# A change to a kernel

A Trainium2 kernel in raw Bass for eight cores. Each change is traced through the code before it is run; then its result is given, and at the end why.

## The inputs

From the reference program:

~~~python
D_MODEL = 1024
BATCH = 8
SEQ = 2048
DEPTH = 2
CHUNK = 64
N_MEM = 256
EPS = 1e-6
N_SUBLAYER_NORMS = 6
GDN_HEADS = 4
GDN_DK = 128
GDN_DV = 128
GDN_QK = GDN_HEADS * GDN_DK
GDN_VW = GDN_HEADS * GDN_DV
GDN_QKV = 2 * GDN_QK + GDN_VW
CONV_W = 4
MLA_HEADS = 4
MLA_Q_RANK = 256
MLA_KV_RANK = 256
MLA_NOPE = 128
MLA_ROPE = 64
MLA_V = 128
MLA_VW = MLA_HEADS * MLA_V
MLA_SCALE = (MLA_NOPE + MLA_ROPE) ** -0.5
ROPE_BASE = 10000.0
Q_BLOCK = 128
E_SECTIONS = (GDN_QKV, GDN_VW, GDN_HEADS, GDN_HEADS, MLA_Q_RANK, MLA_KV_RANK, MLA_ROPE)
E_IN = GDN_QKV + GDN_VW + 2 * GDN_HEADS + MLA_Q_RANK + MLA_KV_RANK + MLA_ROPE
E_MIX = GDN_VW + MLA_VW
LRU_WIDTH = D_MODEL
LRU_BLOCKS = 4
LRU_BW = LRU_WIDTH // LRU_BLOCKS
LRU_C = 8.0
XA_HEADS = 4
XA_HD = D_MODEL // XA_HEADS
D_FF = ((8 * D_MODEL + 3 * 256 - 1) // (3 * 256)) * 256
N_EVEN = (DEPTH + 1) // 2
N_ODD = DEPTH // 2
def setup_inputs(seed: int = 0) -> dict:
    key = jax.random.key(seed)
    ks = list(jax.random.split(key, 40))
    f32 = jnp.float32
    def nrm(shape, fan_in):
        return jax.random.normal(ks.pop(), shape, f32) * (fan_in ** -0.5)
    def gain(shape):
        return 1.0 + 0.05 * jax.random.normal(ks.pop(), shape, f32)
    def small(shape):
        return 0.01 * jax.random.normal(ks.pop(), shape, f32)
    x = jax.random.normal(ks.pop(), (BATCH, SEQ, D_MODEL), f32)
    mem = jax.random.normal(ks.pop(), (BATCH, N_MEM, D_MODEL), f32)
    offset = jax.random.randint(ks.pop(), (BATCH, 1), 0, 64, dtype=jnp.int32) * CHUNK
    positions = (offset + jnp.arange(SEQ, dtype=jnp.int32)[None, :]).astype(jnp.int32)
    e_a_log = jnp.log(jax.random.uniform(ks.pop(), (N_EVEN, GDN_HEADS), f32, 1.0, 16.0))
    dt = jnp.exp(jax.random.uniform(ks.pop(), (N_EVEN, GDN_HEADS), f32,
                                    math.log(1e-3), math.log(1e-1)))
    e_dt_bias = dt + jnp.log(-jnp.expm1(-dt))
    a0 = jax.random.uniform(ks.pop(), (N_ODD, LRU_WIDTH), f32, 0.9, 0.999)
    o_a_param = jnp.log(a0) - jnp.log1p(-a0)
    return {
        "x": x,
        "mem": mem,
        "positions": positions,
        "norm_gains": gain((DEPTH, N_SUBLAYER_NORMS, D_MODEL)),
        "mem_norm": gain((D_MODEL,)),
        "e_w_in": nrm((N_EVEN, D_MODEL, E_IN), D_MODEL),
        "e_conv_w": nrm((N_EVEN, CONV_W, GDN_QKV), CONV_W),
        "e_a_log": e_a_log,
        "e_dt_bias": e_dt_bias,
        "e_o_norm": gain((N_EVEN, GDN_DV)),
        "e_q_norm": gain((N_EVEN, MLA_Q_RANK)),
        "e_kv_norm": gain((N_EVEN, MLA_KV_RANK)),
        "e_w_uq": nrm((N_EVEN, MLA_Q_RANK, MLA_HEADS * (MLA_NOPE + MLA_ROPE)), MLA_Q_RANK),
        "e_w_ukv": nrm((N_EVEN, MLA_KV_RANK, MLA_HEADS * (MLA_NOPE + MLA_V)), MLA_KV_RANK),
        "e_w_out": nrm((N_EVEN, E_MIX, D_MODEL), E_MIX),
        "o_w_in": nrm((N_ODD, D_MODEL, 2 * LRU_WIDTH), D_MODEL),
        "o_conv_w": nrm((N_ODD, CONV_W, LRU_WIDTH), CONV_W),
        "o_conv_b": small((N_ODD, LRU_WIDTH)),
        "o_gate_a_w": nrm((N_ODD, LRU_BLOCKS, LRU_BW, LRU_BW), LRU_BW),
        "o_gate_a_b": small((N_ODD, LRU_WIDTH)),
        "o_gate_x_w": nrm((N_ODD, LRU_BLOCKS, LRU_BW, LRU_BW), LRU_BW),
        "o_gate_x_b": small((N_ODD, LRU_WIDTH)),
        "o_a_param": o_a_param,
        "o_w_out": nrm((N_ODD, LRU_WIDTH, D_MODEL), LRU_WIDTH),
        "xa_wq": nrm((DEPTH, D_MODEL, D_MODEL), D_MODEL),
        "xa_wkv": nrm((DEPTH, D_MODEL, 2 * D_MODEL), D_MODEL),
        "xa_wo": nrm((DEPTH, D_MODEL, D_MODEL), D_MODEL),
        "ffn_w_in": nrm((DEPTH, D_MODEL, 2 * D_FF), D_MODEL),
        "ffn_w_out": nrm((DEPTH, D_FF, D_MODEL), D_FF),
    }
~~~

## The kernel

This version passes the check below. Parts that the changes do not touch are left out, as marked.

~~~python
import numpy as np
import ml_dtypes
import concourse.bass as bass
import concourse.mybir as mybir
from concourse.bass_utils import run_bass_kernel_spmd
F32 = mybir.dt.float32
BF16 = mybir.dt.bfloat16
I32 = mybir.dt.int32
AF = mybir.ActivationFunctionType
ALU = mybir.AluOpType
AX = mybir.AxisListType
SIZE = {F32: 4, BF16: 2, I32: 4}
T = 2048
D = 1024
# ... lines 15 to 19 left out
SB_LO = 16512
# ... lines 21 to 24 left out
        self.sem = sem
# ... lines 26 to 28 left out
    def up(self, *event, by=1):
        self.n += by
        self.counts[event] = self.n
        return by
    def at(self, *event):
        return 1 if self.known is None else self.known[event]
# ... lines 35 to 46 left out
class Map:
    def __init__(self, nc, lo=SB_LO, hi=SB_HI, tag=""):
        self.nc = nc
        self.top = lo
        self.hi = hi
        self.tag = tag
        self.n = 0
    def tile(self, name, shape, dtype, parts=128):
        size = SIZE[dtype]
        for s in shape:
            size *= s
        off = (self.top + 63) // 64 * 64
        assert off + size <= self.hi, "SBUF is full at " + name
        self.top = off + size
        self.n += 1
        t = self.nc.alloc_sbuf_tensor_at("%s_%s%d" % (name, self.tag, self.n), [parts] + list(shape), dtype, offset=off)
        return t[tuple(slice(None) for _ in range(len(shape) + 1))]
# ... lines 64 to 80 left out
def lay_out(nc, plan):
    k = K()
    k.nc = nc
    k.S = Sems(nc, plan)
# ... lines 85 to 89 left out
    k.ps = nc.alloc_psum_tensor("ps", [128, 4096], F32)
# ... lines 91 to 104 left out
    k.ones_bf = m.tile("ones_bf", (128,), BF16)
# ... lines 106 to 113 left out
    core = m.top
# ... lines 115 to 123 left out
    mx = Map(nc, SB_LO, SB_LO + 65536, "f")
    k.hT = mx.tile("hT", (8, T), BF16)
    k.xs = [mx.tile("xs", (D,), F32) for _ in range(8)]
    mx = Map(nc, SB_LO + 32768, SB_LO + 65536, "w")
# ... lines 128 to 142 left out
    mx = Map(nc, SB_LO, SB_LO + 65536, "x")
    k.g_all, k.lnb, k.beta_all, k.gc_all, k.egc, k.egl, k.edec, k.bg, k.lrq, k.lrk, k.r1, k.col = [
        mx.tile(name, (16, 4), F32) for name in ("g_all", "lnb", "beta_all", "gc_all", "egc", "egl", "edec", "bg",
                                                 "lrq", "lrk", "r1", "col")]
    k.lr = mx.tile("lr", (16, 8), F32)
    k.alog = mx.tile("alog", (4,), F32)
    k.dtb = mx.tile("dtb", (4,), F32)
    k.on_col = mx.tile("on_col", (1,), F32)
    k.triu = mx.tile("triu", (128,), F32)
    k.ones_f = mx.tile("ones_f", (128,), F32)
    k.ident_f = mx.tile("ident_f", (128,), F32)
    k.maskA = mx.tile("maskA", (128,), F32)
    k.maskS = mx.tile("maskS", (128,), F32)
    k.same01 = mx.tile("same01", (128,), BF16)
    k.off01 = mx.tile("off01", (128,), BF16)
    k.ssn, k.rsn, k.mhalf = [mx.tile(name, (4,), F32) for name in ("ssn", "rsn", "mhalf")]
    k.gbT = k.junk.bitcast(F32)[0:64, 0:256].rearrange("p (w t) -> p w t", t=128)
    k.sqo, k.dtS = [k.gain[:, 512 * j:512 * j + 512].rearrange("p (h d) -> p h d", d=128) for j in range(2)]
    k.dtA = mx.tile("dtA", h4, F32)
    k.gR = [mx.tile("gR", (2, 4, 128), F32) for _ in range(3)]
    k.S_f = mx.tile("S_f", h4, F32)
    k.egcR = mx.tile("egcR", h4, F32)
    k.decA, k.decAb = [[mx.tile(name, h4, F32) for _ in range(2)] for name in ("decA", "decAb")]
    k.S_b, k.vnew, k.outa = [mx.tile(name, h4, BF16) for name in ("S_b", "vnew", "outa")]
    k.aqkT, k.kdec, k.vb = [
# ... lines 168 to 184 stand in the diff
    k.o1, k.o2 = [mx.tile("o", (T,), BF16) for _ in range(2)]
    m.top = mix
    k.PTm = [m.tile("PTm", (512,), BF16) for _ in range(8)]
    k.rec = m.tile("rec", (512,), F32)
    m.top = cossin
    k.e_wout = m.tile("e_wout", (8, D), BF16)
    m.top = mix + 10752
    k.e_tmp = [m.tile("tmp", (D,), F32)]
    m.top = core
    k.e_tmp.append(m.tile("tmp", (D,), F32))
    m.top = base
# ... lines 196 to 203 left out
    k.PT = [m.tile("PT", (8, 128), BF16) for _ in range(2)]
    k.mx = [m.tile("mx", (4,), F32) for _ in range(2)]
# ... lines 206 to 208 left out
    low = m.top
    assert m.top <= SB_HI // 64 * 64 - 4 * 16384
    m.top = SB_HI // 64 * 64 - 4 * 16384
# ... lines 212 to 217 left out
    for at in (mix, base + 57344 + 1024):
        m.top = at
        k.mem_nT.append(m.tile("mem_nT", (8, 256), BF16))
        k.kT.append(m.tile("kT", (8, 256), BF16))
    m.top = base
# ... lines 223 to 231 left out
    k.f_tmp.append(m.tile("tmp", (D,), F32))
    k.sgate = [k.f_tmp[0][:, 0:512], k.f_tmp[0][:, 512:1024]]
    m.top = base
# ... lines 235 to 253 left out
    m.top = lru
    k.o_tmp = [m.tile("tmp", (D,), F32) for _ in range(2)]
    return k
def bank(k, b, n=1):
    return k.ps[:, b * 512:(b + n) * 512]
# ... lines 259 to 266 left out
def stage_end(k, eng, who, st):
    eng.drain().then_inc(k.S("stage_end").sem, k.S("stage_end").up(who, st))
def stage_begin(k, eng, st):
    i = STAGES.index(st)
    if i > 0:
        eng.wait_ge(k.S("stage_end").sem, 5 * i)
def act_norm_sums(k, st, tiles):
    act, S = k.nc.scalar, k.S
# ... lines 275 to 282 left out
def act_norm_rstd(k, st, tiles):
    act, S = k.nc.scalar, k.S
# ... lines 285 to 288 left out
    act.activation(out=k.rs[:, a:b], in_=k.ss[:, a:b], func=AF.Ln, bias=float(D * EPS)).then_inc(
        r.sem, r.up(st, a, "ln"))
    act.wait_ge(r.sem, r.n)
    act.activation(out=k.rs[:, a:b], in_=k.rs[:, a:b], func=AF.Exp, scale=-0.5).then_inc(r.sem, r.up(st, a))
def act_norm_hT(k, st, tiles, hT, col0, banks):
    act, S = k.nc.scalar, k.S
# ... lines 295 to 300 left out
    dve, S = k.nc.vector, k.S
# ... lines 302 to 320 left out
    pe, S = k.nc.tensor, k.S
# ... lines 322 to 331 left out
def sp_gain(k, st, row):
    S = k.S
    k.nc.sync.dma_start(out=k.gain, in_=row.partition_broadcast(128)).then_inc(S("gain_in").sem, S("gain_in").up(st, by=16))
def dve_gain(k, st):
    S = k.S
# ... lines 337 to 339 left out
def act_post(k, st, t, py):
    act, S = k.nc.scalar, k.S
# ... lines 342 to 350 left out
    act.activation(out=k.rs2[:, t:t + 1], in_=k.ss2[:, t:t + 1], func=AF.Ln, bias=float(D * EPS)).then_inc(
        q.sem, q.up(st, t, "ln"))
    act.wait_ge(q.sem, q.n)
    act.activation(out=k.rs2[:, t:t + 1], in_=k.rs2[:, t:t + 1], func=AF.Exp, scale=-0.5).then_inc(
        r.sem, r.up(st, t))
def dve_post(k, st, i, t, py, tmp, tiles):
    dve, S = k.nc.vector, k.S
# ... lines 358 to 362 left out
def pool_post(k, st, i, t, tmp):
    pool, S = k.nc.gpsimd, k.S
    pool.wait_ge(S("dve_post").sem, S("dve_post").at(st, t))
    pool.tensor_tensor(out=k.x[:, t, :], in0=k.x[:, t, :], in1=tmp[i % 2], op=ALU.add).then_inc(
        S("pool_x").sem, S("pool_x").up(st, t))
def pe_out(k, st, src, wout, base):
    pe, S = k.nc.tensor, k.S
# ... lines 370 to 375 left out
        py = bank(k, base + 2 * (i % 2), 2)
# ... lines 377 to 383 left out
    pe, S = k.nc.tensor, k.S
# ... lines 385 to 389 left out
def act_out(k, st, base):
    act, S, l = k.nc.scalar, k.S, int(st[-1])
    a, sq, q = S("xa_act"), S("act_sumsq"), S("act_post_sq")
    for t in range(18):
        if t < 16:
            act_post(k, st, t, bank(k, base + 2 * (t % 2), 2))
        if t == 2:
# ... lines 397 to 403 left out
            act.activation(out=k.rsm, in_=k.ssm, func=AF.Ln, bias=float(D * EPS)).then_inc(a.sem, a.up(l, "memln"))
            act.wait_ge(a.sem, a.n)
            act.activation(out=k.rsm, in_=k.rsm, func=AF.Exp, scale=-0.5).then_inc(a.sem, a.up(l, "memrs"))
# ... lines 407 to 414 left out
    act, S = k.nc.scalar, k.S
# ... lines 416 to 429 left out
    dve, S = k.nc.vector, k.S
# ... lines 431 to 448 left out
def sp_front(k):
    sp, S, d = k.nc.sync, k.S, k.dram
    xv = d["x"].rearrange("(t p) d -> p t d", p=128)
    for t in range(16):
        if t == 1:
            sp_gain(k, "mla", d["norm_gains"][0, 0, :])
            sp.dma_start(out=k.ident, in_=d["ident_bf"]).then_inc(S("ident_in").sem, S("ident_in").up(by=16))
        if t == 3:
            sp.dma_start(out=k.posi, in_=d["positions"].partition_broadcast(128)).then_inc(
                S("pos_in").sem, S("pos_in").up("pos", by=16))
            sp.dma_start(out=k.invf, in_=d["inv_freq"]).then_inc(S("pos_in").sem, S("pos_in").up("all", by=16))
        if t == 6:
            for name, dst in (("ones_bf", k.ones_bf), ("rank_cols", k.rank_cols), ("conv_cols", k.conv_cols),
                              ("kmask_bf", k.ka[64:AUG, :])):
                sp.dma_start(out=dst, in_=d[name]).then_inc(
                    S("consts").sem, S("consts").up("all" if name == "kmask_bf" else name, by=16))
# ... lines 465 to 467 left out
        sp.dma_start(out=k.xs[t % 8], in_=xv[:, t, :]).then_inc(s.sem, s.up(t, by=16))
    stage_end(k, sp, "sp", "front")
def pool_front(k):
    pool, S, d = k.nc.gpsimd, k.S, k.dram
    w_in = d["e_w_in"][0].rearrange("(kc kp) n -> kp kc n", kp=128)
    g = S("front_pool")
    for name, dst, c0, c1 in (("wlat", k.wlat, 2056, 2568), ("wkr", k.wkr, 2568, 2632), ("wz", k.wz, 1536, 2048),
                              ("wab", k.wab, 2048, 2056)):
        pool.dma_start(out=dst, in_=w_in[:, :, c0:c1]).then_inc(S(name + "_in").sem, S(name + "_in").up(by=16))
# ... lines 477 to 481 left out
    for hf in range(2):
# ... lines 483 to 490 left out
        for c in range(12):
# ... lines 492 to 496 left out
            if hf == 0 and c == 8:
                pool.wait_ge(S("dve_h").sem, S("dve_h").at("front", 9))
                pool.dma_start(out=k.wz1, in_=w_in[:, :, 1536:2048]).then_inc(S("wz1_in").sem, S("wz1_in").up(by=16))
# ... lines 500 to 502 left out
def pool_group_load(k, n):
    pool, S = k.nc.gpsimd, k.S
# ... lines 505 to 508 left out
    pool.dma_start(out=k.wsl[n % 6], in_=k.dram["e_w_in"][0].rearrange("(kc kp) n -> kp kc n", kp=128)[
        :, :, c * 128:(c + 1) * 128]).then_inc(s.sem, s.up(n, by=16))
def pool_front_rstd(k, t):
    pool, S = k.nc.gpsimd, k.S
# ... lines 513 to 515 left out
    pool.tensor_scalar(out=col, in0=k.ss[:, t:t + 1], scalar1=float(D * EPS), scalar2=None, op0=ALU.add).then_inc(
# ... lines 517 to 520 left out
    pool, S = k.nc.gpsimd, k.S
# ... lines 522 to 530 left out
    pe, S = k.nc.tensor, k.S
# ... lines 532 to 589 left out
    pe, S = k.nc.tensor, k.S
# ... lines 591 to 605 left out
    pe, S = k.nc.tensor, k.S
# ... lines 607 to 618 left out
    pe, S = k.nc.tensor, k.S
# ... lines 620 to 630 left out
    pe, S = k.nc.tensor, k.S
# ... lines 632 to 646 left out
def pe_sums(k, hf, c):
    pe, S = k.nc.tensor, k.S
# ... lines 649 to 656 left out
    act, S = k.nc.scalar, k.S
# ... lines 658 to 690 left out
    act, S = k.nc.scalar, k.S
# ... lines 692 to 695 left out
    act, S = k.nc.scalar, k.S
# ... lines 697 to 703 left out
    act, S = k.nc.scalar, k.S
# ... lines 705 to 709 left out
    act, S = k.nc.scalar, k.S
# ... lines 711 to 717 left out
    act, S = k.nc.scalar, k.S
# ... lines 719 to 724 left out
            r.sem, r.up(tb, j, "ln"))
# ... lines 726 to 728 left out
    act, S = k.nc.scalar, k.S
# ... lines 730 to 732 left out
        before = (hf, c - 3) if c >= 3 else (0, 9 + c)
# ... lines 734 to 737 left out
    act, S = k.nc.scalar, k.S
# ... lines 739 to 745 left out
    dve, S = k.nc.vector, k.S
# ... lines 747 to 770 left out
    dve, S = k.nc.vector, k.S
# ... lines 772 to 778 left out
    dve, S = k.nc.vector, k.S
# ... lines 780 to 806 left out
    dve, S = k.nc.vector, k.S
# ... lines 808 to 828 left out
    dve, S = k.nc.vector, k.S
# ... lines 830 to 870 left out
    pe, S = k.nc.tensor, k.S
# ... lines 872 to 917 left out
    pe, S = k.nc.tensor, k.S
# ... lines 919 to 930 left out
    pe, S = k.nc.tensor, k.S
# ... lines 932 to 934 left out
    pe, S = k.nc.tensor, k.S
# ... lines 936 to 958 left out
    pe, S = k.nc.tensor, k.S
# ... lines 960 to 967 left out
    pe, S = k.nc.tensor, k.S
# ... lines 969 to 973 left out
    pe, S = k.nc.tensor, k.S
# ... lines 975 to 977 left out
    pe, S = k.nc.tensor, k.S
# ... lines 979 to 981 left out
        pe.wait_ge(a.sem, a.at(i - 1, "S"))
# ... lines 983 to 991 left out
    pe, S = k.nc.tensor, k.S
# ... lines 993 to 1003 left out
    pe, S = k.nc.tensor, k.S
    pe.wait_ge(S("gdn_dve").sem, S("gdn_dve").at(i, "outa"))
    turns(pe, bf4(k, 7, 0), k.outa, k.ident).then_inc(S("gdn_pe").sem, S("gdn_pe").up(i, "outT"))
def act_gdn(k):
    act, S = k.nc.scalar, k.S
# ... lines 1009 to 1012 left out
    act.activation(out=k.alog, in_=k.alog, func=AF.Exp).then_inc(a.sem, a.up("alog"))
    act.activation(out=k.lnb, in_=k.abraw[:, :, 4:8], func=AF.Exp, scale=-1.0).then_inc(a.sem, a.up("e-b"))
    act.activation(out=k.lr, in_=k.ssq, func=AF.Ln, bias=EPS).then_inc(a.sem, a.up("lr"))
    act.wait_ge(a.sem, a.at("e-b"))
    act.activation(out=k.lnb, in_=k.lnb, func=AF.Ln, bias=1.0).then_inc(a.sem, a.up("lnb"))
    act.wait_ge(v.sem, v.at("dt"))
    act.activation(out=k.g_all, in_=k.g_all, func=AF.Exp).then_inc(a.sem, a.up("ge"))
    act.wait_ge(a.sem, a.n)
    act.activation(out=k.g_all, in_=k.g_all, func=AF.Ln, bias=1.0).then_inc(a.sem, a.up("gl"))
    act.activation(out=k.beta_all, in_=k.lnb, func=AF.Exp, scale=-1.0).then_inc(a.sem, a.up("beta"))
    act.wait_ge(e.sem, e.at("sums"))
    act.activation(out=flat(k.egc), in_=bank(k, 6)[:, 0:64], func=AF.Exp).then_inc(a.sem, a.up("egc"))
    act.activation(out=flat(k.egl), in_=bank(k, 6)[:, 64:128], func=AF.Exp).then_inc(a.sem, a.up("egl"))
    act.wait_ge(v.sem, v.at("edec0"))
    act.activation(out=flat(k.edec), in_=flat(k.edec), func=AF.Exp).then_inc(a.sem, a.up("edec"))
    act.wait_ge(v.sem, v.at("bg0"))
    act.activation(out=flat(k.bg), in_=flat(k.bg), func=AF.Exp).then_inc(a.sem, a.up("bg"))
# ... lines 1030 to 1032 left out
def act_gdn_round(k, p):
    act, S = k.nc.scalar, k.S
# ... lines 1035 to 1053 left out
        act.wait_ge(v.sem, v.at(r, "S"))
        act.copy(out=k.S_b, in_=k.S_f).then_inc(a.sem, a.up(r, "S"))
# ... lines 1056 to 1068 left out
    if there(j):
# ... lines 1070 to 1072 left out
        act.activation(out=k.egcR, in_=k.gR[j % 3][:, 0, :, :], func=AF.Exp).then_inc(a.sem, a.up(j, "egcR"))
        act.wait_ge(e.sem, e.at(j, "W"))
        act.activation(out=k.wT[j % 2], in_=b4(k, chain(k, j)), func=AF.Copy, scale=-1.0).then_inc(
            a.sem, a.up(j, "W"))
    if there(r):
# ... lines 1078 to 1081 left out
        act.activation(out=k.mixT[:, 0:4, blk], in_=bf4(k, 7, 0), func=AF.Copy, scale=k.on_col[:, 0:1]).then_inc(
# ... lines 1083 to 1087 left out
    act, S = k.nc.scalar, k.S
# ... lines 1089 to 1100 left out
    act, S = k.nc.scalar, k.S
# ... lines 1102 to 1104 left out
    act, S = k.nc.scalar, k.S
# ... lines 1106 to 1111 left out
def dve_gdn(k):
    dve, S = k.nc.vector, k.S
# ... lines 1114 to 1120 left out
    dve.tensor_tensor(out=k.g_all, in0=k.abraw[:, :, 0:4], in1=k.dtb.unsqueeze(1).to_broadcast([128, 16, 4]),
                      op=ALU.add).then_inc(v.sem, v.up("dt"))
# ... lines 1123 to 1128 left out
    dve.tensor_scalar(out=k.lrq, in0=k.lr[:, :, 0:4], scalar1=-0.5, scalar2=-0.5 * float(np.log(128.0)), op0=ALU.mult,
                      op1=ALU.add).then_inc(v.sem, v.up("lrq"))
# ... lines 1131 to 1148 left out
    dve.tensor_tensor(out=k.bg, in0=k.r1, in1=k.gc_all, op=ALU.add).then_inc(v.sem, v.up("bg0"))
    dve.wait_ge(v.sem, v.at("edec1"))
    dve.tensor_tensor(out=k.edec, in0=k.edec, in1=k.lrk, op=ALU.add).then_inc(v.sem, v.up("edec0"))
# ... lines 1152 to 1156 left out
def dve_gdn_round(k, p):
    dve, S = k.nc.vector, k.S
# ... lines 1159 to 1193 left out
    if there(r):
        dve.wait_ge(e.sem, e.at(r, "dS"))
        dve.wait_ge(a.sem, a.at(r - 1, "S") if r else a.at("egl"))
# ... lines 1197 to 1199 left out
        ins.then_inc(v.sem, v.up(r, "S"))
# ... lines 1201 to 1203 left out
        dve.tensor_reduce(out=k.ssn, in_=k.sqo, axis=AX.X, op=ALU.add).then_inc(v.sem, v.up(r, "ssn"))
# ... lines 1205 to 1222 left out
def dve_Y(k, i, j):
    dve, S = k.nc.vector, k.S
# ... lines 1225 to 1228 left out
        dve.wait_ge(g.sem, g.at(i, "Y0"))
    else:
        dve.wait_ge(v.sem, v.at(i, "Y", j - 1))
    dve.tensor_tensor(out=Y[(j + 1) % 2], in0=b4(k, chain(k, i) + 2), in1=Y[j % 2], op=ALU.add).then_inc(
        v.sem, v.up(i, "Y", j))
# ... lines 1234 to 1239 stand in the diff
    for p in range(-1, 18):
        pool_gdn_round(k, p)
    stage_end(k, pool, "pool", "gdn")
def pool_gdn_round(k, p):
    pool, S = k.nc.gpsimd, k.S
# ... lines 1245 to 1255 left out
    if there(n):
        gR = k.gR[n % 3]
        pool.wait_ge(S("gR%d_in" % (n % 3)).sem, S("gR%d_in" % (n % 3)).at(n))
        for w, dt, mask, what in ((1, k.dtS, k.maskS, "dtS"), (0, k.dtA, k.maskA, "dtA")):
            if n:
                pool.wait_ge(a.sem, a.at(n - 1, "decAb" if w else "decA"))
            pool.tensor_tensor(out=dt, in0=gR[:, w], in1=bc_h(mask), op=ALU.add).then_inc(g.sem, g.up(n, what))
# ... lines 1263 to 1266 left out
    if there(r):
# ... lines 1268 to 1270 left out
        pool.tensor_scalar(out=k.rsn, in0=k.ssn, scalar1=1.0 / 128, scalar2=EPS, op0=ALU.mult, op1=ALU.add).then_inc(
# ... lines 1272 to 1281 left out
def sp_gdn(k):
    sp, S = k.nc.sync, k.S
# ... lines 1284 to 1286 left out
    for t, src in ((k.alog, d["e_a_log"][0]), (k.dtb, d["e_dt_bias"][0])):
        sp.dma_start(out=t, in_=src.partition_broadcast(128)).then_inc(
            S("gdn_consts").sem, S("gdn_consts").up("gates", by=16))
    for name, t in (("triu_f32", k.triu), ("ones_f32", k.ones_f), ("maskA_f32", k.maskA), ("maskS_f32", k.maskS),
                    ("ident_f32", k.ident_f), ("same01_bf", k.same01), ("off01_bf", k.off01)):
        sp.dma_start(out=t, in_=d[name]).then_inc(S("gdn_consts2").sem, S("gdn_consts2").up(name, by=16))
    sp.dma_start(out=k.on_col, in_=d["e_o_norm"][0].rearrange("(p o) -> p o", o=1)).then_inc(
        S("gdn_consts2").sem, S("gdn_consts2").up("all", by=16))
    sp.wait_ge(S("gdn_dve").sem, S("gdn_dve").at("gbT"))
    for w in range(2):
        sp.dma_start(out=k.gates[w], in_=k.gbT[:, w, :]).then_inc(S("gates_out").sem, S("gates_out").up(w, by=16))
    sp.wait_ge(S("gates_out").sem, 32)
    for i in range(16):
# ... lines 1300 to 1303 left out
        for w in range(2):
            sp.dma_start(out=k.gR[n][:, w, :, :], in_=k.gates[w, 4 * i:4 * i + 4, :].partition_broadcast(128)).then_inc(
                S("gR%d_in" % n).sem, S("gR%d_in" % n).up(i if w else (i, 0), by=16))
    stage_end(k, sp, "sp", "gdn")
AUG = 82
UNITS_A = [(h, g) for h in range(4) for g in range(4)]
def tops(u):
    g = UNITS_A[u][1]
    out = []
    for j in range(4):
        nk = (4 * g + j + 1) * 128
        out.append((j, 0, 0, min(nk, 1024)))
        if nk > 1024:
            out.append((j, 1, 1024, nk))
    return out
def turn(u, what):
    n = sum(len(tops(w)) + 1 for w in range(u))
# ... lines 1321 to 1330 left out
def share(u, kb):
    if u + 1 >= 16:
        return [], False
    steps = 4 * UNITS_A[u][1] + 4
    n = len(tops(u + 1))
    lo, hi = [min(n, x * n // (steps - 2)) for x in (kb, kb + 1)]
    return list(range(lo, hi)), kb == steps - 2
def nth(u, kb):
    return sum(4 * UNITS_A[w][1] + 4 for w in range(u)) + kb
def step_of(n):
    u = 0
    while n >= 4 * UNITS_A[u][1] + 4:
# ... lines 1343 to 1348 stand in the diff
    for h in range(4):
        sp.dma_start(out=k.qa[h][64:AUG, :], in_=d["qmask_bf"]).then_inc(S("qmask_in").sem, S("qmask_in").up(h, by=16))
    sp.wait_ge(S("pool_qrope").sem, S("pool_qrope").at(3, 1))
    r = S("qrope_in")
    for h in range(4):
        for j, o in enumerate((k.o1, k.o2)):
            sp.dma_start(out=k.qa[h][32 * j:32 * j + 32, :], in_=o[32 * h:32 * h + 32, :]).then_inc(
                r.sem, r.up(h, j, by=16))
# ... lines 1357 to 1372 stand in the diff
        pool.wait_ge(S("dve_qrope").sem, S("dve_qrope").at(tb, 1))
        pool.tensor_tensor(out=k.o1[:, tbs], in0=k.rot[0], in1=k.rot[1], op=ALU.subtract).then_inc(q.sem, q.up(tb, 0))
        pool.wait_ge(S("dve_qrope").sem, S("dve_qrope").at(tb, 3))
        pool.tensor_tensor(out=k.o2[:, tbs], in0=k.rot[2], in1=k.rot[3], op=ALU.add).then_inc(q.sem, q.up(tb, 1))
    w_o = d["e_w_out"][0].rearrange("(kc kp) n -> kp kc n", kp=128)
# ... lines 1378 to 1383 stand in the diff
    what, h, tb = PROJ[n]
    return (k.S("dve_v") if what == "v" else k.S("act_qk")), PROJ[n]
def pe_mla(k):
    pe, S = k.nc.tensor, k.S
    stage_begin(k, pe, "mla")
    pe.wait_ge(S("wu_in").sem, S("wu_in").at("ukv"))
    for tb in range(4):
# ... lines 1391 to 1393 left out
        for j in range(2):
            c0 = 512 + 128 * j
            mm(pe, bank(k, 2 * (tb % 2) + j), [(k.wuq[:, kc, c0:c0 + 128], k.c_qnT[:, kc, tbs]) for kc in range(2)]
               ).then_inc(S("pe_qrope").sem, S("pe_qrope").up(tb, j))
    for n, (what, h, tb) in enumerate(PROJ):
# ... lines 1399 to 1403 left out
        if what == "q":
            ins = mm(pe, pb, [(k.wuq[:, kc, h * 128:(h + 1) * 128], k.c_qnT[:, kc, tbs]) for kc in range(2)])
        elif what == "k":
            ins = mm(pe, pb, [(k.wukv[:, kc, h * 128:(h + 1) * 128], k.c_kvnT[:, kc, tbs]) for kc in range(2)])
        else:
            t = tb * 4 + h
            ins = mm(pe, pb, [(k.c_kvnT[:, kc, t * 128:(t + 1) * 128], k.wukv[:, kc, 512:1024]) for kc in range(2)])
        ins.then_inc(S("pe_proj").sem, S("pe_proj").up(what, h, tb))
    pe.wait_ge(S("act_qk").sem, S("act_qk").at("k", 3, 3))
    pe.wait_ge(S("dve_v").sem, S("dve_v").at("v", 3, 3))
    pe.wait_ge(S("qrope_in").sem, S("qrope_in").at(3, 1))
    pe.wait_ge(S("qmask_in").sem, S("qmask_in").at(3))
# ... lines 1416 to 1434 stand in the diff
        w, prior = turn_before(n)
        s = k.S("dve_top")
        k.nc.tensor.wait_ge(s.sem, s.at(w, prior))
def pe_top(k, u, what):
    pe, S = k.nc.tensor, k.S
    h, g = UNITS_A[u]
    j, _, c0, c1 = tops(u)[what]
# ... lines 1442 to 1444 left out
    for c in range(c0, c1, 512):
        ce = min(c + 512, c1)
        ins = mm(pe, out[:, c - c0:ce - c0], [(k.qn[h][:, blk], k.kn[h][:, c:ce]),
# ... lines 1448 to 1450 left out
    pe, S = k.nc.tensor, k.S
# ... lines 1452 to 1457 left out
def group_cols(u, kb):
    g = UNITS_A[u][1]
    q0 = max(0, kb - 4 * g) * 128
    return q0, slice(g * 512 + q0, (g + 1) * 512)
# ... lines 1462 to 1474 stand in the diff
def pe_pv(k, u, kb):
    pe, S = k.nc.tensor, k.S
    h, g = UNITS_A[u]
# ... lines 1478 to 1490 stand in the diff
    for what, h, tb in PROJ:
        if what == "v":
            continue
        act.wait_ge(S("pe_proj").sem, S("pe_proj").at(what, h, tb))
# ... lines 1495 to 1522 stand in the diff
    stage_begin(k, dve, "mla")
    dve.memset(k.mz, 0.0).then_inc(S("dve_neg").sem, S("dve_neg").up("zero"))
    q = S("dve_qrope")
    for tb in range(4):
# ... lines 1527 to 1531 left out
        for j, (x, table) in enumerate(((x1, k.cos), (x2, k.sin), (x1, k.sin), (x2, k.cos))):
            dve.tensor_tensor(out=k.rot[j], in0=x, in1=table[:, tbs], op=ALU.mult).then_inc(q.sem, q.up(tb, j))
    for n, (what, h, tb) in enumerate(PROJ):
        if what == "v":
            dve.wait_ge(S("pe_proj").sem, S("pe_proj").at(what, h, tb))
            dve.tensor_copy(out=k.Vm[:, tb * 4 + h, :], in_=bank(k, 4 + n % 4)).then_inc(
                S("dve_v").sem, S("dve_v").up(what, h, tb))
    for what in range(len(tops(0))):
        dve_top(k, 0, what)
    dve_row(k, 0)
    for u in range(16):
        for kb in range(4 * UNITS_A[u][1] + 4):
            tiles, row = share(u, kb)
            for what in tiles:
# ... lines 1546 to 1552 stand in the diff
    j, place, c0, c1 = tops(u)[what]
    dve.wait_ge(S("pe_top").sem, S("pe_top").at(u, what))
    if what == 0 and u:
        dve.wait_ge(S("dve_neg").sem, S("dve_neg").at(u - 1))
    dve.tensor_reduce(out=k.tops[:, place, j:j + 1], in_=bank(k, top_bank(u, what), 2)[:, 0:c1 - c0], axis=AX.X,
                      op=ALU.max).then_inc(S("dve_top").sem, S("dve_top").up(u, what))
def dve_row(k, u):
    dve, S = k.nc.vector, k.S
    h, g = UNITS_A[u]
# ... lines 1562 to 1575 left out
                             op1=ALU.subtract).then_inc(m.sem, m.up(u))
    dve.wait_ge(S("pe_top").sem, S("pe_top").at(u, -1))
    dve.tensor_copy(out=k.qa[h][64:66, g * 512:(g + 1) * 512], in_=bank(k, top_bank(u, -1))[64:66, :]).then_inc(
        t.sem, t.up(u, -1))
def dve_norm_out(k, u):
# ... lines 1581 to 1588 stand in the diff
    kv = d["xa_wkv"][l].rearrange("(kc kp) n -> kp kc n", kp=128)
    for name, t, src in (("xwk", k.xwk, kv[:, :, 0:D]),
                         ("xwqT", k.xwqT, d["xa_wqT"][l].rearrange("(c p) n -> p c n", p=128)),
                         ("xwv", k.xwv, kv[:, :, D:2 * D])):
        s = S(name + "_in")
        pool.dma_start(out=t, in_=src).then_inc(s.sem, s.up(l, by=16))
def pool_xa_last_weight(k, l):
    pool, S, d = k.nc.gpsimd, k.S, k.dram
    pool.wait_ge(S("xa_pe").sem, S("xa_pe").at(l, "memT", 1))
    pool.dma_start(out=k.xwo, in_=d["xa_wo"][l].rearrange("(c p) n -> p c n", p=128)).then_inc(
        S("xwo_in").sem, S("xwo_in").up(l, by=16))
def pool_xa(k, l):
    pool, S, d = k.nc.gpsimd, k.S, k.dram
    st = "xa%d" % l
    g = S("pool_post")
    for t in range(16):
        col = k.rs2[:, t:t + 1]
        pool.wait_ge(S("act_post_sq").sem, S("act_post_sq").at(st, t))
        pool.tensor_scalar(out=col, in0=k.ss2[:, t:t + 1], scalar1=float(D * EPS), scalar2=None, op0=ALU.add).then_inc(
# ... lines 1608 to 1612 left out
        if t == 2:
# ... lines 1614 to 1616 left out
            pool.dma_start(out=k.wout1, in_=d["ffn_w_out"][l].rearrange("(fc fp) n -> fp fc n", fp=128)[:, 0:11, :]
                           ).then_inc(S("wout1_in").sem, S("wout1_in").up(l, by=16))
# ... lines 1619 to 1622 left out
def sp_xa(k, l):
    sp, S, d = k.nc.sync, k.S, k.dram
# ... lines 1625 to 1628 left out
    sp.dma_start(out=k.gain2, in_=d["norm_gains"][l, 3, :].partition_broadcast(128)).then_inc(
        S("gain2_in").sem, S("gain2_in").up(l, by=16))
    sp.wait_ge(S("pe_y").sem, S("pe_y").at(st, 0))
    sp.dma_start(out=k.gain3, in_=d["norm_gains"][l, 4, :].partition_broadcast(128)).then_inc(
        S("gain3_in").sem, S("gain3_in").up(l, by=16))
    stage_end(k, sp, "sp", "out%d" % l)
def pe_xa(k, l):
    pe, S = k.nc.tensor, k.S
# ... lines 1637 to 1643 left out
    for kc in range(8):
# ... lines 1645 to 1680 left out
    pe, S = k.nc.tensor, k.S
# ... lines 1682 to 1692 left out
    pe, S = k.nc.tensor, k.S
# ... lines 1694 to 1706 left out
    pe, S = k.nc.tensor, k.S
# ... lines 1708 to 1717 left out
def pe_xa_PT(k, l, t):
    pe, S = k.nc.tensor, k.S
    a, v, e = S("xa_act"), S("xa_dve"), S("xa_pe")
    pe.wait_ge(v.sem, v.at(l, "P", t))
    if t:
        pe.wait_ge(a.sem, a.at(l, "PT", t - 1))
# ... lines 1724 to 1726 left out
    ins.then_inc(e.sem, e.up(l, "PT", t))
def pe_xa_out(k, l, t):
    pe, S = k.nc.tensor, k.S
    st = "xa%d" % l
    a, v = S("xa_act"), S("xa_dve")
    pe.wait_ge(a.sem, a.at(l, "PT", t))
# ... lines 1733 to 1737 left out
    py = bank(k, 4 + 2 * (t % 2), 2)
# ... lines 1739 to 1742 left out
def act_xa(k, l):
    act, S = k.nc.scalar, k.S
# ... lines 1745 to 1748 left out
    act.activation(out=k.rs, in_=k.ss, func=AF.Ln, bias=float(D * EPS)).then_inc(rs.sem, rs.up(("xa", l), "ln"))
    act.wait_ge(rs.sem, rs.n)
    act.activation(out=k.rs, in_=k.rs, func=AF.Exp, scale=-0.5).then_inc(rs.sem, rs.up(("xa", l), 0))
    act_memory(k, l, "kT", k.kT[l])
    for kc in (0, 2, 4, 6):
# ... lines 1754 to 1760 left out
    for n in range(17):
        if 8 <= n < 16:
            act_ffn_hT(k, l, n - 8, 0)
        if n >= 1:
            t = n - 1
            act.wait_ge(e.sem, e.at(l, "PT", t))
            if t >= 2:
                act.wait_ge(S("pe_y").sem, S("pe_y").at(st, t - 2))
            act.copy(out=k.PT[t % 2], in_=bank_bf(k, 1).rearrange("p (c t) -> p c t", t=128)).then_inc(
                a.sem, a.up(l, "PT", t))
# ... lines 1771 to 1786 left out
    act, S = k.nc.scalar, k.S
# ... lines 1788 to 1792 left out
    act, S = k.nc.scalar, k.S
# ... lines 1794 to 1798 left out
def act_xa_exp(k, l, t):
    act, S = k.nc.scalar, k.S
# ... lines 1801 to 1803 left out
    if t >= 2:
        act.wait_ge(e.sem, e.at(l, "PT", t - 2))
# ... lines 1806 to 1809 left out
def dve_xa(k, l):
    dve, S = k.nc.vector, k.S
    st = "xa%d" % l
    e, a, v, h = S("xa_pe"), S("xa_act"), S("xa_dve"), S("dve_h")
    scale = 256.0 ** -0.5
# ... lines 1815 to 1823 left out
    for kc in (1, 3, 5, 7):
# ... lines 1825 to 1830 left out
    for n in range(17):
        if n < 16:
            p = n % 2
            dve.wait_ge(e.sem, e.at(l, "S", n))
            if n >= 2:
                dve.wait_ge(a.sem, a.at(l, "exp", n - 2))
            dve.tensor_reduce(out=k.mx[p], in_=bank(k, 2, 2).rearrange("p (h m) -> p h m", m=256), axis=AX.X,
                              op=ALU.max).then_inc(v.sem, v.up(l, "mx", n))
            dve.wait_ge(v.sem, v.n)
            dve.tensor_scalar(out=k.nmx[p], in0=k.mx[p], scalar1=-scale, scalar2=None, op0=ALU.mult).then_inc(
# ... lines 1841 to 1865 left out
    dve, S = k.nc.vector, k.S
# ... lines 1867 to 1871 left out
    dve, S = k.nc.vector, k.S
# ... lines 1873 to 1877 left out
def pool_ffn_wgu(k, l, n):
    pool, S = k.nc.gpsimd, k.S
# ... lines 1880 to 1883 left out
    pool.dma_start(out=k.wgu[n % 2], in_=k.dram["ffn_w_in"][l, g]).then_inc(w.sem, w.up(l, n, by=16))
def pool_ffn_rstd(k, l, t):
    pool, S = k.nc.gpsimd, k.S
# ... lines 1887 to 1889 left out
    pool.tensor_scalar(out=col, in0=k.ss[:, t:t + 1], scalar1=float(D * EPS), scalar2=None, op0=ALU.add).then_inc(
# ... lines 1891 to 1893 left out
def pool_ffn(k, l):
    pool, S, d = k.nc.gpsimd, k.S, k.dram
    st = "ffn%d" % l
    w_out = d["ffn_w_out"][l].rearrange("(fc fp) n -> fp fc n", fp=128)
    for n in range(2, 22):
        pool_ffn_wgu(k, l, n)
        if n < 8:
            a, b = 2 * n - 4, min(2 * n - 2, 11)
            pool.dma_start(out=k.wout2[:, a:b, :], in_=w_out[:, 11 + a:11 + b, :]).then_inc(
                S("wout2_in").sem, S("wout2_in").up(l, n, by=16))
# ... lines 1904 to 1914 left out
def sp_ffn(k, l):
    sp, S, d = k.nc.sync, k.S, k.dram
# ... lines 1917 to 1919 left out
    if l == 0:
        sp.wait_ge(S("dve_h").sem, S("dve_h").at(("ffn", 0), 15))
        sp.dma_start(out=k.gain3, in_=d["norm_gains"][1, 0, :].partition_broadcast(128)).then_inc(
            S("lru_gain_in").sem, S("lru_gain_in").up(by=16))
# ... lines 1924 to 1931 left out
    pe, S = k.nc.tensor, k.S
# ... lines 1933 to 1941 left out
    pe, S = k.nc.tensor, k.S
# ... lines 1943 to 1984 left out
    act, S = k.nc.scalar, k.S
# ... lines 1986 to 1992 left out
    act, S = k.nc.scalar, k.S
# ... lines 1994 to 1998 left out
    act, S = k.nc.scalar, k.S
# ... lines 2000 to 2022 left out
    dve, S = k.nc.vector, k.S
# ... lines 2024 to 2030 left out
    dve, S = k.nc.vector, k.S
# ... lines 2032 to 2060 left out
    pool, S = k.nc.gpsimd, k.S
# ... lines 2062 to 2094 left out
    pool, S, n = k.nc.gpsimd, k.S, UNITS[u][0]
# ... lines 2096 to 2101 left out
    pool, S, d, n = k.nc.gpsimd, k.S, k.dram, UNITS[u][0]
# ... lines 2103 to 2112 left out
    pool, S = k.nc.gpsimd, k.S
# ... lines 2114 to 2121 left out
    pool, S = k.nc.gpsimd, k.S
# ... lines 2123 to 2128 left out
    sp, S, d = k.nc.sync, k.S, k.dram
    stage_begin(k, sp, "lru")
    sp.dma_start(out=k.lru_cols, in_=d["lru_cols"]).then_inc(S("lru_cols_in").sem, S("lru_cols_in").up(by=16))
# ... lines 2132 to 2135 left out
    pe, S = k.nc.tensor, k.S
# ... lines 2137 to 2180 left out
    pe, S = k.nc.tensor, k.S
# ... lines 2182 to 2192 left out
    pe, S = k.nc.tensor, k.S
# ... lines 2194 to 2211 left out
    act, S = k.nc.scalar, k.S
# ... lines 2213 to 2274 left out
    act, S = k.nc.scalar, k.S
# ... lines 2276 to 2282 left out
    act, S = k.nc.scalar, k.S
# ... lines 2284 to 2288 left out
    act, S = k.nc.scalar, k.S
# ... lines 2290 to 2297 left out
    dve, S = k.nc.vector, k.S
# ... lines 2299 to 2345 left out
    dve, S = k.nc.vector, k.S
# ... lines 2347 to 2352 left out
    dve, S = k.nc.vector, k.S
# ... lines 2354 to 2374 left out
    pool, S, d = k.nc.gpsimd, k.S, k.dram
# ... lines 2376 to 2399 left out
    S, d = k.S, k.dram
# ... lines 2401 to 2498 left out
    nc, _ = build(plan)
# ... lines 2500 to 2516 left out
        for name, _, _ in INPUTS:
# ... lines 2518 to 2526 left out
~~~

## The check

Each version is built for the chip and then run in the instruction-level simulator with its race detector on. The run must end, and the outputs must be finite and agree with the reference within bounds. A version can fail by a data race, a semaphore race, a deadlock, NaN or inf, wrong values, a read of memory that it has not written, or a refusal by the build. The simulator fills memory that was never written with NaN and refuses most reads of bytes that still belong to an earlier tile. The race detector takes semaphore waits and drains, with what follows from them, as order. Queue order serves between TensorE's matmuls and transposes, except in the row-tile case below; on another engine it does not order a compute instruction's write after an earlier compute instruction's read, whatever the distance. It also counts as data races, when nothing orders them, two engines on one PSUM bank and 32-partition quadrant, reads included; two matmuls from different row tiles of one tiling mode into one bank and quadrant; and two Pool instructions in which different Q7 cores both read or both write the same 16 partitions, the cores being counted from each operand's start partition. A wait on an engine's compute instruction covers its earlier compute instructions. Most reads of SBUF or PSUM bytes last written under another tensor's name are refused, padding included.

## Change 1, to the kernel above

~~~diff
--- before.py
+++ after.py
@@ -168,17 +168,21 @@
         [mx.tile(name, h4, BF16) for _ in range(3)] for name in ("aqkT", "kdec", "vb")]
     k.U0, k.Lo, k.kbg, k.TT, k.wT, k.qgT = [
         [mx.tile(name, h4, BF16) for _ in range(2)] for name in ("U0", "Lo", "kbg", "TT", "wT", "qgT")]
+    assert mx.top <= SB_LO + 65536 - 7168
+    mx = Map(nc, SB_LO + 65536 - 7168, SB_LO + 65536, "u")
+    k.wuq = mx.tile("wuq", (2, 768), BF16)
+    k.wukv = mx.tile("wukv", (2, 1024), BF16)
     mm_ = Map(nc, k.mix_lo + 16384, k.mix_lo + 32768, "y")
     k.Pb, k.Qb, k.Yb = [
         [[mm_.tile(name, h4, BF16) for _ in range(2)] for _ in range(2)] for name in ("Pb", "Qb", "Yb")]
     m.top = core
-    k.wuq = m.tile("wuq", (2, 768), BF16)
-    k.wukv = m.tile("wukv", (2, 1024), BF16)
     k.kn = [m.tile("kn", (T,), BF16) for _ in range(4)]
     k.Vm = m.tile("Vm", (16, 512), BF16)
     k.qa = [m.tile("qa", (T,), BF16) for _ in range(4)]
     k.mz = m.tile("mz", (4, 66), BF16)
     k.tops = m.tile("tops", (2, 4), F32)
+    k.acc = [m.tile("acc", (512,), F32) for _ in range(2)]
+    k.ones_a = m.tile("ones_a", (128,), F32)
     k.qn = [k.mixT[:, 4 + h, :] for h in range(4)]
     mx = Map(nc, SB_LO, SB_LO + 65536, "q")
     k.rot = [mx.tile("rot", (512,), F32) for _ in range(4)]
@@ -1234,6 +1238,10 @@
 def pool_gdn(k):
     pool, S, d = k.nc.gpsimd, k.S, k.dram
     stage_begin(k, pool, "gdn")
+    pool.dma_start(out=k.wuq, in_=d["w_uq"].rearrange("(kc kp) n -> kp kc n", kp=128)).then_inc(
+        S("wu_in").sem, S("wu_in").up("uq", by=16))
+    pool.dma_start(out=k.wukv, in_=d["w_ukv"].rearrange("(kc kp) n -> kp kc n", kp=128)).then_inc(
+        S("wu_in").sem, S("wu_in").up("ukv", by=16))
     pool.wait_ge(S("gdn_consts2").sem, S("gdn_consts2").at("all"))
     pool.wait_ge(S("gdn_dve").sem, S("gdn_dve").at("col"))
     pool.wait_ge(S("gdn_dve").sem, S("gdn_dve").at("mhalf"))
@@ -1343,6 +1351,22 @@
         n -= 4 * UNITS_A[u][1] + 4
         u += 1
     return u, n
+SLOTS = []
+for _u in range(16):
+    for _kb in range(4 * UNITS_A[_u][1] + 4):
+        SLOTS.append((_u, _kb))
+        if _kb == 2 and _u:
+            SLOTS.append((_u - 1, "sum"))
+SLOTS.append((15, "sum"))
+SLOT_NO = {what: n for n, what in enumerate(SLOTS)}
+def slot_free(k, eng, n):
+    S = k.S
+    if n >= 2:
+        u, kb = SLOTS[n - 2]
+        if kb == "sum":
+            eng.wait_ge(S("act_rec").sem, S("act_rec").at(u, "ln"))
+        else:
+            eng.wait_ge(S("act_exp").sem, S("act_exp").at(u, kb))
 def sp_mla(k):
     sp, S, d = k.nc.sync, k.S, k.dram
     stage_begin(k, sp, "mla")
@@ -1357,16 +1381,15 @@
     sp.wait_ge(r.sem, r.n)
     xv = d["x"].rearrange("(t p) d -> p t d", p=128)
     for q in range(4):
+        if q == 3:
+            sp.wait_ge(S("act_qk").sem, S("act_qk").at("k", 3, 3))
+            sp.wait_ge(S("dve_v").sem, S("dve_v").at("v", 3, 3))
         sp.dma_start(out=k.x[:, q * 4:(q + 1) * 4, :], in_=xv[:, q * 4:(q + 1) * 4, :]).then_inc(
             S("x_in").sem, S("x_in").up(q, by=16))
     stage_end(k, sp, "sp", "mla")
 def pool_mla(k):
     pool, S, d = k.nc.gpsimd, k.S, k.dram
     stage_begin(k, pool, "mla")
-    pool.dma_start(out=k.wuq, in_=d["w_uq"].rearrange("(kc kp) n -> kp kc n", kp=128)).then_inc(
-        S("wu_in").sem, S("wu_in").up("uq", by=16))
-    pool.dma_start(out=k.wukv, in_=d["w_ukv"].rearrange("(kc kp) n -> kp kc n", kp=128)).then_inc(
-        S("wu_in").sem, S("wu_in").up("ukv", by=16))
     q = S("pool_qrope")
     for tb in range(4):
         tbs = slice(tb * 512, (tb + 1) * 512)
@@ -1378,6 +1401,19 @@
     for h in range(2):
         pool.dma_start(out=k.e_wout[:, 4 * h:4 * h + 4, :], in_=w_o[:, 4 * h:4 * h + 4, :]).then_inc(
             S("wout_in").sem, S("wout_in").up("out0" if h else ("out0", 0), by=16))
+    s = S("pool_acc")
+    pool.memset(k.ones_a, 1.0).then_inc(s.sem, s.up("ones"))
+    for n, (u, kb) in enumerate(x for x in SLOTS if x[1] != "sum"):
+        q0, _ = group_cols(u, kb)
+        acc, PT = k.acc[u % 2][:, q0:512], k.PTm[n % 8][:, 0:512 - q0]
+        pool.wait_ge(S("act_exp").sem, S("act_exp").at(u, kb))
+        if kb == 0:
+            if u >= 2:
+                pool.wait_ge(S("pe_sums").sem, S("pe_sums").at(u - 2))
+            pool.tensor_copy(out=acc, in_=PT).then_inc(s.sem, s.up(u, kb))
+        else:
+            pool.wait_ge(s.sem, s.n)
+            pool.tensor_tensor(out=acc, in0=acc, in1=PT, op=ALU.add).then_inc(s.sem, s.up(u, kb))
     stage_end(k, pool, "pool", "mla")
 PROJ = [(what, h, tb) for tb in range(4) for h in range(4) for what in ("q", "k", "v")]
 def proj_done(k, n):
@@ -1416,19 +1452,31 @@
     for what in range(len(tops(0))):
         pe_top(k, 0, what)
     pe_row(k, 0)
-    for u in range(16):
-        steps = 4 * UNITS_A[u][1] + 4
-        pe_scoresT(k, u, 0)
-        for kb in range(steps):
-            if kb + 1 < steps:
-                pe_scoresT(k, u, kb + 1)
+    pe_slot(k, 0)
+    for n, (u, kb) in enumerate(SLOTS):
+        first = n + 1 < len(SLOTS) and SLOTS[n + 1][1] == 0
+        if n + 1 < len(SLOTS) and not first:
+            pe_slot(k, n + 1)
+        if kb != "sum":
             tiles, row = share(u, kb)
             for what in tiles:
                 pe_top(k, u + 1, what)
             if row:
                 pe_row(k, u + 1)
             pe_pv(k, u, kb)
+        if first:
+            pe_slot(k, n + 1)
     stage_end(k, pe, "pe", "mla")
+def pe_slot(k, n):
+    pe, S = k.nc.tensor, k.S
+    u, kb = SLOTS[n]
+    if kb != "sum":
+        pe_scoresT(k, u, kb)
+        return
+    slot_free(k, pe, n)
+    pe.wait_ge(S("pool_acc").sem, S("pool_acc").at(u, 4 * UNITS_A[u][1] + 3))
+    pe.matmul(bank(k, 4 + n % 2), k.ones_a, k.acc[u % 2], start=True, stop=True).then_inc(
+        S("pe_sums").sem, S("pe_sums").up(u))
 def pe_wait_turn(k, u, what):
     n = turn(u, what)
     if n >= 2:
@@ -1462,13 +1510,12 @@
 def pe_scoresT(k, u, kb):
     pe, S = k.nc.tensor, k.S
     h, g = UNITS_A[u]
-    n = nth(u, kb)
+    n = SLOT_NO[u, kb]
     q0, cols = group_cols(u, kb)
     blk = slice(kb * 128, (kb + 1) * 128)
     if kb == 0:
         pe.wait_ge(S("dve_top").sem, S("dve_top").at(u, -1))
-    if n >= 2:
-        pe.wait_ge(S("act_exp").sem, S("act_exp").at(*step_of(n - 2)))
+    slot_free(k, pe, n)
     mm(pe, bank(k, 4 + n % 2)[:, 0:512 - q0], [(k.kn[h][:, blk], k.qn[h][:, cols]),
                                                (k.ka[0:AUG, blk], k.qa[h][0:AUG, cols])]
        ).then_inc(S("pe_scores").sem, S("pe_scores").up(u, kb))
@@ -1478,13 +1525,12 @@
     n = nth(u, kb)
     q0, _ = group_cols(u, kb)
     stop = kb == 4 * g + 3
-    if kb == 0 and u:
-        pe.wait_ge(S("dve_oT").sem, S("dve_oT").at(u - 1))
+    if kb == 0 and u >= 2:
+        pe.wait_ge(S("dve_oT").sem, S("dve_oT").at(u - 2))
     pe.wait_ge(S("act_exp").sem, S("act_exp").at(u, kb))
     PT = k.PTm[n % 8][:, 0:512 - q0]
-    pe.matmul(bank(k, 6)[:, q0:512], k.Vm[:, kb, h * 128:(h + 1) * 128], PT, start=(kb == 0), stop=stop)
-    pe.matmul(bank(k, 7)[:, q0:512], k.ones_bf, PT, start=(kb == 0), stop=stop).then_inc(
-        S("pe_pv").sem, S("pe_pv").up(u, kb))
+    pe.matmul(bank(k, 6 + u % 2)[:, q0:512], k.Vm[:, kb, h * 128:(h + 1) * 128], PT, start=(kb == 0),
+              stop=stop).then_inc(S("pe_pv").sem, S("pe_pv").up(u, kb))
 def act_mla(k):
     act, S = k.nc.scalar, k.S
     stage_begin(k, act, "mla")
@@ -1495,28 +1541,31 @@
         dst = k.qn[h] if what == "q" else k.kn[h]
         act.copy(out=dst[:, tb * 512:(tb + 1) * 512], in_=bank(k, 4 + PROJ.index((what, h, tb)) % 4)).then_inc(
             S("act_qk").sem, S("act_qk").up(what, h, tb))
-    for u in range(16):
-        for kb in range(4 * UNITS_A[u][1] + 4):
+    for u, kb in SLOTS:
+        if kb == "sum":
+            act_rec(k, u)
+        else:
             act_expT(k, u, kb)
-        act_rec(k, u)
     stage_end(k, act, "act", "mla")
 def act_rec(k, u):
     act, S = k.nc.scalar, k.S
     r = S("act_rec")
-    act.wait_ge(S("pe_pv").sem, S("pe_pv").at(u, 4 * UNITS_A[u][1] + 3))
+    act.wait_ge(S("pe_sums").sem, S("pe_sums").at(u))
     if u:
         act.wait_ge(S("dve_oT").sem, S("dve_oT").at(u - 1))
-    act.activation(out=k.rec, in_=bank(k, 7), func=AF.Ln).then_inc(r.sem, r.up(u, "ln"))
+    act.activation(out=k.rec, in_=bank(k, 4 + SLOT_NO[u, "sum"] % 2), func=AF.Ln).then_inc(r.sem, r.up(u, "ln"))
     act.wait_ge(r.sem, r.n)
     act.activation(out=k.rec, in_=k.rec, func=AF.Exp, scale=-1.0).then_inc(r.sem, r.up(u))
 def act_expT(k, u, kb):
     act, S = k.nc.scalar, k.S
     n = nth(u, kb)
+    b = 4 + SLOT_NO[u, kb] % 2
     w = 512 - group_cols(u, kb)[0]
     act.wait_ge(S("pe_scores").sem, S("pe_scores").at(u, kb))
     if n >= 8:
         act.wait_ge(S("pe_pv").sem, S("pe_pv").at(*step_of(n - 8)))
-    act.activation(out=k.PTm[n % 8][:, 0:w], in_=bank(k, 4 + n % 2)[:, 0:w], func=AF.Exp, scale=192.0 ** -0.5
+        act.wait_ge(S("pool_acc").sem, S("pool_acc").at(*step_of(n - 8)))
+    act.activation(out=k.PTm[n % 8][:, 0:w], in_=bank(k, b)[:, 0:w], func=AF.Exp, scale=192.0 ** -0.5
                    ).then_inc(S("act_exp").sem, S("act_exp").up(u, kb))
 def dve_mla(k):
     dve, S = k.nc.vector, k.S
@@ -1546,7 +1595,9 @@
                 dve_top(k, u + 1, what)
             if row:
                 dve_row(k, u + 1)
-        dve_norm_out(k, u)
+            if kb == 3 and u:
+                dve_norm_out(k, u - 1)
+    dve_norm_out(k, 15)
     stage_end(k, dve, "dve", "mla")
 def dve_top(k, u, what):
     dve, S = k.nc.vector, k.S
@@ -1581,8 +1632,9 @@
     dve, S = k.nc.vector, k.S
     h, g = UNITS_A[u]
     o = S("dve_oT")
+    dve.wait_ge(S("pe_pv").sem, S("pe_pv").at(u, 4 * g + 3))
     dve.wait_ge(S("act_rec").sem, S("act_rec").at(u))
-    dve.tensor_tensor(out=k.qn[h][:, g * 512:(g + 1) * 512], in0=bank(k, 6), in1=k.rec, op=ALU.mult).then_inc(
+    dve.tensor_tensor(out=k.qn[h][:, g * 512:(g + 1) * 512], in0=bank(k, 6 + u % 2), in1=k.rec, op=ALU.mult).then_inc(
         o.sem, o.up(u))
 def pool_xa_weights(k, l):
     pool, S, d = k.nc.gpsimd, k.S, k.dram
~~~

### Trace

1. The diff, in order.
- lay_out: `wuq` and `wukv` leave the `core` area for the last 7168 bytes of the 65536-byte area at `SB_LO`. `core` gains `acc` (two F32 [512]) and `ones_a` (F32 [128]).
- pool_gdn: gains the two weight DMAs on `wu_in`; pool_mla loses them.
- New `SLOTS`, `SLOT_NO`, `slot_free`.
- sp_mla: two waits before the fourth x load.
- pool_mla: accumulates the PT tiles into `acc`, semaphore `pool_acc`.
- pe_mla, pe_slot, pe_scoresT: banks 4 and 5 alternate by slot; an fp32 sums matmul signals `pe_sums`.
- pe_pv: output bank 6 + u%2, no ones matmul.
- ACT: runs through `SLOTS`; act_rec reads the sum slot's bank; act_expT gains a Pool wait.
- DVE: norm_out(u-1) moves to (u, 3); it reads bank 6 + u%2 and waits on `pe_pv`.

2. Space. `wuq` is 2*768*2 = 3072 bytes and `wukv` 4096, exactly 7168. Map "x", with h4 taken as (4,128): twelve 256-byte tiles 3072, `lr` 512, three small tiles 192, five F32 matrices 2560, two bf16 512, three small 192, giving 7040. Then `dtA` 2048, `gR` 12288, `S_f` and `egcR` 4096, decay tiles 8192, twelve bf16 tiles 12288, twelve more bf16 tiles 12288: total 58240. The assertion's limit is 58368, so it holds. In `core`, 7168 bytes leave and 4608 arrive, so the new tiles stay inside the old footprint.

3. Are the early weights safe in their new place? The DMA follows `stage_begin(k, pool, "gdn")`, which waits on every engine's drained end of front, so `xs` and the front weights there are finished with. Map "x" stops below 58368, and map "q" (`rot` 8192, `o1`/`o2` 8192) ends at 16384. Lines 128 to 142 are left out, so a tile of map "w" that gdn still reads cannot be excluded by sight; map "x" already reuses much of that area in gdn.

4. Does the x load overwrite the weights before their last read? Taking `k.x` to start at `SB_LO` (its line is left out), load q=3 covers bytes 49152 to 65536, and loads 0 to 2 end below the weights. Before q=3 SP waits for `dve_v` at ("v",3,3), the last PROJ entry. That DVE copy waited for `pe_proj` at the same event, and matmuls complete in program order by the Trainium skill's TensorE page. All readers of `wuq` and `wukv`, pe_qrope included, are therefore done.
On the reading side, `wu_in` at "ukv" is 32, the full total of both DMAs, so their completion order is immaterial.

5. Does moving `kn`, `Vm` and `qa` downward hit live data? They fall in bytes that the old mla tiles also occupied, and they are written after the mla barrier. `e_tmp[1]` at `core` now lies over `kn[0]`, but belongs to the later output stage. Closed by the stage barrier.

6. SLOTS by hand. u=0: (0,0)..(0,3) are slots 0-3. u=1: (1,0),(1,1),(1,2) are 4-6, (0,"sum") is 7, (1,3) is 8. The sum uses bank 5. PE at n=6 issues slot 7: `slot_free` looks at slot 5, (1,1), and waits on its exp, which empties bank 5. Slot 8 in bank 4 waits for exp (1,2); slot 9 in bank 5 waits for `act_rec` at (0,"ln"), the Ln that read it. So every reuse of banks 4 and 5 follows the ACT read. act_expT and act_rec use the same `SLOT_NO` parity. First use of the banks follows the `act_qk` and `dve_v` waits that end the projections.

7. Pool accumulation. For kb=0, q0 is 0 for every g, so the copy writes all 512 columns. For g=0, kb=1: q0=128, acc[:,128:512] plus PT[:,0:384]. These match the causal columns of the old ones matmul. PT is ordered by `act_exp`; each add waits for `s.n`, its predecessor. The copy for u>=2 waits for `pe_sums` at u-2, the last reader of that buffer. All operands start at partition 0 and lie in SBUF, so cores keep their own partitions and Pool never touches PSUM.
Is PTm freed for both readers? act_expT waits for `pe_pv` and `pool_acc` at step n-8, and Pool's `n` counts without sums as `nth` does. Both are covered.

8. The sums matmul. F32 operands [128,128] and [128,512] produce one 2 KiB bank with start and stop set. `ones_a` is written by the memset, earlier in `pool_acc` than the awaited (u,last) count. Result: the column sum on all 128 partitions, in fp32.
The name `pe_sums` may already serve front (that function's body is left out). A one-element key cannot clash with a (hf,c) key, and `up` keeps counting upward, so a shared semaphore would still work.

9. Output banks. pv(u,0) for u>=2 waits for `dve_oT` at u-2, the reader of the same bank. While DVE reads bank 6 for u=0, PE writes bank 7 for u=1. norm_out overwrites `qn` of unit u only after `pe_pv` of its last step, so the score and top matmuls that read those columns are over. The single `rec` is protected: Ln of u waits for oT(u-1).

10. Can the waits close a cycle? PE at (u,2) blocks in the sum on `pool_acc` at (u-1,last), which needs exp (u-1,last); its score and its n-8 values are earlier. exp (u,2) has its score issued before the sum. Then ACT's rec(u-1) needs `pe_sums` and oT(u-2), the latter from DVE at (u-1,3). DVE at (u,3) needs rec(u-1) and pv(u-1,last), both reached. In a g=0 unit of four steps, the row comes at kb=2, before norm_out at kb=3, and PE issues it at (u,2) right after the sum; score (u+1,0) follows pv(u,3). Pool at (u,0) needs sum u-2, issued around (u-1,2). Pool never needs a later unit.

11. The end. PE at (15,15) issues slot (15,"sum") before the last pv; it needs Pool's (15,15), which needs only exp (15,15), whose score is already issued. `SLOTS[n+1][1] == 0` is false for "sum", and the index is guarded. rec(15) waits for oT(14), done at (15,3). norm_out(15) then waits for pv (15,15) and rec(15). No cycle appears.

12. Removed waits. Dropping PE's wait on oT(u-1) is matched by two output banks. act_rec's lost `pe_pv` wait reappears in dve_norm_out, where the bank is read.

13. Weighing. No fault was found. The riskiest new access is the x load over the relocated weights, closed by `sp.wait_ge(S("dve_v").sem, S("dve_v").at("v", 3, 3))`; next is Pool's read of PTm, closed by the `pool_acc` wait in act_expT. What remains is the unseen map "w". The forecast is a pass.

Verdict before the run: it passes the check (chance of passing: 85 in 100).

### Result

The version passed the check. It also gave the right result on a Trainium2 chip.

## Why change 1 passed

A near version failed with a data race:

~~~text
PsumBankConflict: PSUM bank conflict (core 0): DVE READ(ps) and the earlier PE WRITE(ps) both use PSUM bank 7, partitions 0-31, and nothing orders them: the earlier instruction is PE instruction #3926 and engine DVE is only synchronized with PE instructions through #3925.
Prior Instruction I-5330 :  PE Matmult out=[dt.float32@ps_set+3968:[[4096, 128], [1, 128]]] in=[dt.bfloat16@PTm_50_195_set:[[512, 128], [1, 128]], dt.bfloat16@Vm_33_172_set+8064:[[8192, 128], [1, 128]]] start_tensor_calc=False stop_tensor_calc=True tile_size=(128, 128) tile_position=(0, 0)  update:S[pe_pv]++1
[cut]
~~~

From that version to this one:

~~~diff
--- before.py
+++ after.py
@@ -1633,4 +1633,5 @@
     h, g = UNITS_A[u]
     o = S("dve_oT")
+    dve.wait_ge(S("pe_pv").sem, S("pe_pv").at(u, 4 * g + 3))
     dve.wait_ge(S("act_rec").sem, S("act_rec").at(u))
     dve.tensor_tensor(out=k.qn[h][:, g * 512:(g + 1) * 512], in0=bank(k, 6 + u % 2), in1=k.rec, op=ALU.mult).then_inc(
~~~

The near version breaks at the last unit's normalisation. The change lets `act_rec` wait for `pe_sums`, where it used to wait for `pe_pv`. For units 0 to 14 the last pv matmul is queued before its unit's sum, so the count on the sum also covers it; the check's rule is that a wait on an engine's compute instruction covers its earlier compute instructions.

At the end this reverses. At slot (15, 15), `pe_slot(k, n + 1)` issues the (15, "sum") matmul, and only afterwards does `pe_pv(k, u, kb)` issue the last pv. So `act_rec` at 15 says nothing about that pv. In `dve_norm_out`, `dve.wait_ge(S("pe_pv").sem, S("pe_pv").at(u, 4 * g + 3))` supplies the order before bank 6 + 15 % 2 = 7 is read.

The near version lacks exactly that line, and its message fits unit 15 (h = 3, g = 3). `Vm` offset 8064 is 15*512 + 3*128, and output offset 3968 is 7*512 + 384, with q0 = 384 at kb = 15. DVE was synchronised only through #3925, likely the sum matmul, and the write is #3926. A write and a read by two engines on one bank and 32-partition quadrant must be ordered: the check's rule, and the Trainium skill's PSUM rule too.

The trace in hindsight. The forecast was right. Step 12 decided it: the lost `pe_pv` wait "reappears in dve_norm_out, where the bank is read". Step 11 had the decisive order, the sum before the last pv, but did not join the two: it used that order only to look for a cycle. Step 13 ranked the x load over the weights highest, while the near version's run puts the break at `dve_norm_out` for unit 15. Steps 3, 4 and 8 rested partly on left-out lines (map "w", the start of `k.x`, front's `pe_sums`); the pass settles these for the simulator, and the chip gave the right result as well.

To carry over. When a wait on one matmul stands in for a wait on another, check the issue order of the two on TensorE for the last trip of the loop as well as a middle one. A software-pipelined tail can reverse that order.
